# A change to a kernel

A Trainium2 kernel in raw Bass for eight cores. Each change is traced through the code before it is run; then its result is given, and at the end why.

## The inputs

From the reference program:

~~~python
D_MODEL = 1024
BATCH = 16
SEQ = 2048
DEPTH = 2
A_HEADS = 8
A_NOPE = 64
A_ROPE = 32
A_V = 64
A_Q_LORA = 256
A_KV_LORA = 128
ROPE_THETA = 10000.0
Q_BLOCK = 128
B_HEADS = 8
B_HEAD_DIM = 64
B_GROUPS = ((128, 1), (512, 4), (2048, 16))
C_HEADS = 8
C_KV_HEADS = 2
C_HEAD_DIM = 64
C_RADIUS = 128
N_BUCKETS = 32
MAX_DISTANCE = 1024
D_FF_DENSE = 2816
N_EXPERTS = 8
TOP_K = 2
D_FF_EXPERT = 3584
N_BRANCH = 3
EPS = 1e-6
NEG_INF = -1e30
A_COLS = A_Q_LORA + A_KV_LORA + A_ROPE
B_COLS = 3 * B_HEADS * B_HEAD_DIM
C_COLS = (C_HEADS + 2 * C_KV_HEADS) * C_HEAD_DIM
G_COLS = N_BRANCH * D_MODEL
IN_COLS = A_COLS + B_COLS + C_COLS + G_COLS
kernel_name = 'hybrid_gated_mla_dilated_swa_moe_encoder'
def setup_inputs(seed: int = 0) -> dict:
    key = jax.random.key(seed)
    ks = iter(jax.random.split(key, 32))
    n_dense = (DEPTH + 1) // 2
    n_moe = DEPTH // 2
    L = DEPTH
    def nrm(shape, scale):
        return jax.random.normal(next(ks), shape, jnp.float32) * scale
    def gain(shape):
        return 1.0 + nrm(shape, 0.05)
    return {
        'x': nrm((BATCH, SEQ, D_MODEL), 1.0),
        'norm1_g': gain((L, D_MODEL)),
        'w_in': nrm((L, D_MODEL, IN_COLS), D_MODEL ** -0.5),
        'q_norm_g': gain((L, A_Q_LORA)),
        'w_uq': nrm((L, A_Q_LORA, A_HEADS * (A_NOPE + A_ROPE)), A_Q_LORA ** -0.5),
        'kv_norm_g': gain((L, A_KV_LORA)),
        'w_ukv': nrm((L, A_KV_LORA, A_HEADS * (A_NOPE + A_V)), A_KV_LORA ** -0.5),
        'sink_logit': nrm((L, C_HEADS), 0.5),
        'rel_bias': nrm((N_BUCKETS, B_HEADS + C_HEADS), 0.5),
        'w_branch_a': nrm((L, A_HEADS * A_V, D_MODEL), (A_HEADS * A_V) ** -0.5),
        'w_branch_b': nrm((L, B_HEADS * B_HEAD_DIM, D_MODEL), (B_HEADS * B_HEAD_DIM) ** -0.5),
        'w_branch_c': nrm((L, C_HEADS * C_HEAD_DIM, D_MODEL), (C_HEADS * C_HEAD_DIM) ** -0.5),
        'w_out': nrm((L, D_MODEL, D_MODEL), D_MODEL ** -0.5),
        'norm2_g': gain((L, D_MODEL)),
        'ffn_w_gate': nrm((n_dense, D_MODEL, D_FF_DENSE), D_MODEL ** -0.5),
        'ffn_w_up': nrm((n_dense, D_MODEL, D_FF_DENSE), D_MODEL ** -0.5),
        'ffn_w_down': nrm((n_dense, D_FF_DENSE, D_MODEL), D_FF_DENSE ** -0.5),
        'router_w': nrm((n_moe, D_MODEL, N_EXPERTS), D_MODEL ** -0.5),
        'exp_w_gate': nrm((n_moe, N_EXPERTS, D_MODEL, D_FF_EXPERT), D_MODEL ** -0.5),
        'exp_w_up': nrm((n_moe, N_EXPERTS, D_MODEL, D_FF_EXPERT), D_MODEL ** -0.5),
        'exp_w_down': nrm((n_moe, N_EXPERTS, D_FF_EXPERT, D_MODEL), D_FF_EXPERT ** -0.5),
        'final_g': gain((D_MODEL,)),
    }
~~~

## The kernel

This version passes the check below. Parts that the changes do not touch are left out, as marked.

~~~python
import math
from contextlib import ExitStack
import numpy as np
import concourse.bass as bass
import concourse.mybir as mybir
from concourse.bass_utils import run_bass_kernel_spmd
F32 = mybir.dt.float32
BF16 = mybir.dt.bfloat16
I32 = mybir.dt.int32
AF = mybir.ActivationFunctionType
ALU = mybir.AluOpType
AX = mybir.AxisListType
S = 2048
D = 1024
KC = 8
NT = 4
TW = 512
NL = 2
A_COLS = 416
B0 = 416
C0 = 1952
G0 = 2720
IN_COLS = 5792
DFF = 2816
NE = 8
DFE = 3584
GW = 2048
EPS = 1e-6
NCORES = 8
NSEQ = 2
ENGS = ["pe", "act", "dve", "pool", "sp"]
SEM_ROLL = 24000
ARENA_GROUPS = ("Y", "A")
NG = DFE // 512
NTOK = NSEQ * S
BLK = 512
NBLK = NTOK * 2 // BLK + NE - 1
NPAD = NBLK - NTOK * 2 // BLK
TROWS = NE * NTOK + NPAD * BLK
XROWS = NTOK + BLK
RC_W8, RC_I, RC_B, RC_EO, RC_GP, RC_P = 0, 8, 16, 40, 48, 56
EVAC = "dve"
class Slot:
    def __init__(self, prog, name):
        self.sem = prog._new_sem("s_" + name)
        self.count = 0
class Prog:
# ... lines 48 to 61 left out
    def _new_sem(self, name):
        s = self.stack.enter_context(self.nc.semaphore(name))
        self.sems.append(s)
        return len(self.sems) - 1
# ... lines 66 to 85 left out
        for tok, kind in deps:
# ... lines 87 to 96 left out
    def _update(self, tok, reads, writes):
# ... lines 98 to 108 left out
        for k in writes:
            self.state[k] = [tok, []]
    def do_fence(self, groups):
        best = {}
        for g in groups:
            for t in self.fence.get(g, ()):
                if t[0] not in best or best[t[0]][1] < t[1]:
                    best[t[0]] = t
        dead = [k for k in self.state if k[0] in groups]
        for k in dead:
            st = self.state.pop(k)
            toks = list(st[1])
            if st[0] is not None:
                toks.append(st[0])
            for t in toks:
                if t[0] not in best or best[t[0]][1] < t[1]:
                    best[t[0]] = t
        for g in groups:
            self.fence[g] = list(best.values())
    def op(self, eng, fn, reads=(), writes=()):
        waits = self._deps(eng, reads, writes)
        if self.eng_cnt[eng] >= SEM_ROLL:
            self.nroll += 1
            self.eng_sem[eng] = self._new_sem("e_%s_%d" % (eng, self.nroll))
            self.eng_cnt[eng] = 0
        self.eng_cnt[eng] += 1
        tok = (self.eng_sem[eng], self.eng_cnt[eng], eng, False)
        self.ops[eng].append((fn, waits, self.eng_sem[eng], 1))
        self._update(tok, reads, writes)
    def dma(self, eng, fn, slot, reads=(), writes=()):
        waits = self._deps(eng, reads, writes)
        slot.count += 16
        tok = (slot.sem, slot.count, eng, True)
        self.ops[eng].append((fn, waits, slot.sem, 16))
        self._update(tok, reads, writes)
    def wait_all(self, eng, keys):
        waits = self._deps(eng, keys, ())
        self.ops[eng].append((None, waits, None, 0))
# ... lines 147 to 151 left out
            def run(e, lst):
                for fn, waits, semid, inc in lst:
                    for (sid, val) in waits:
                        e.wait_ge(sems[sid], val)
                    if fn is None:
                        continue
                    fn(e).then_inc(sems[semid], inc)
            @block.tensor
            def _(e):
                run(e, ops["pe"])
            @block.scalar
            def _(e):
                run(e, ops["act"])
            @block.vector
            def _(e):
                run(e, ops["dve"])
            @block.gpsimd
            def _(e):
                run(e, ops["pool"])
            @block.sync
            def _(e):
                run(e, ops["sp"])
def _t5_bucket(rel):
    nb = 16
    max_exact = 8
    ret = np.where(rel > 0, nb, 0)
    n = np.abs(rel)
    nf = np.maximum(n, 1).astype(np.float32)
    large = max_exact + (np.log(nf / np.float32(max_exact)) / np.float32(math.log(1024 / max_exact))
                         * np.float32(nb - max_exact)).astype(np.int32)
    large = np.minimum(large, nb - 1)
    return ret + np.where(n < max_exact, n, large)
def _const_tables():
    half = 16
# ... lines 186 to 196 left out
    mult = np.zeros((16, 4, 512), np.float32)
# ... lines 198 to 201 left out
    mult = mult.reshape(16, GW)
    ident = np.eye(128, dtype=np.float32)
    return rope, oh, mult, ident
def build(nseq=NSEQ, dbg=None, stop=99, do_tables=True, xp=0, flags=()):
    nc = bass.Bass("TRN2", target_bir_lowering=False)
    def din(name, shape, dt=F32):
        return nc.dram_tensor(name, list(shape), dt, kind="ExternalInput").ap()
# ... lines 209 to 223 left out
    c_tri_d = din("c_tri", [128, 128])
    c_tok_d = din("c_tok", [128, NTOK // 128], I32)
    c_tab_d = din("c_tab", [TROWS // 4, 8], I32)
    c_gbc_d = din("c_gbc", [2, 128, D])
    gains_d = din("gains", [128, 40])
    qg_d = din("qg", [128, 4])
    kvg_d = din("kvg", [128, 2])
    sinkb_d = din("sinkb", [128, 16])
    c_rope_d = din("c_rope", [128, S])
    c_oh_d = din("c_oh", [32, GW])
    c_mult_d = din("c_mult", [16, GW])
    c_ident_d = din("c_ident", [128, 128])
    out_d = nc.dram_tensor("out", [nseq, S, D], F32, kind="ExternalOutput").ap()
    ebf_d = [nc.dram_tensor("ebf%d" % i, [NE * NG * 128, 4096], BF16, kind="Internal").ap() for i in range(3)]
    tab_d = nc.dram_tensor("tab", [TROWS // 4, 8], I32, kind="Internal").ap()
    tab_rows = bass.AP(tab_d.tensor, 0, [[2, TROWS], [1, 2]])
    xres_d = nc.dram_tensor("xres", [XROWS, D], F32, kind="Internal").ap()
    h2_d = nc.dram_tensor("h2", [XROWS, D], BF16, kind="Internal").ap()
    out_flat = bass.AP(out_d.tensor, 0, [[D, nseq * S], [1, D]])
    gtab_d = nc.dram_tensor("gtab", [16, GW], BF16, kind="Internal").ap()
    tabb_d = nc.dram_tensor("tabb", [128, 8 * 640], BF16, kind="Internal").ap()
    tabc_d = nc.dram_tensor("tabc", [128, 8 * 384], BF16, kind="Internal").ap()
    vb_d = nc.dram_tensor("vb", [S, 768], BF16, kind="Internal").ap()
    dbg_d = None
    if dbg is not None:
        dbg_d = nc.dram_tensor("dbg", [128, 12 * S], BF16, kind="ExternalOutput").ap()
    with ExitStack() as st:
        P = Prog(nc, st)
        def sb(name, shape, dt):
            return st.enter_context(nc.sbuf_tensor(name, list(shape), dt))
        xT = sb("xT", [128, KC, S], F32)
        hT = sb("hT", [128, KC, S], BF16)
        arena = sb("arena", [128, 49152], BF16)
        wx = sb("wx", [128, 7168], BF16)
        ident = sb("ident", [128, 128], F32)
        onesb = sb("onesb", [128, 128], BF16)
        cst = sb("cst", [128, 8], F32)
        csum = sb("csum", [128, 8], F32)
        gains = sb("gains_sb", [128, 40], F32)
# ... lines 263 to 265 left out
        psall = st.enter_context(nc.psum_tensor("ps", [128, 4096], F32))
        ps = [psall[:, i * 512:(i + 1) * 512] for i in range(8)]
        def cv(off, n, dt=BF16):
            if dt == BF16:
                return arena[:, off:off + n]
            return arena[:, off:off + 2 * n].bitcast(F32)
        slots = {}
        def slot(name):
            if name not in slots:
                slots[name] = Slot(P, name)
            return slots[name]
        PSK = [("PS", i) for i in range(8)]
        def mm(out, lhsT, rhs, start, stop, reads, writes):
            P.op("pe", lambda e: e.matmul(out, lhsT=lhsT, rhs=rhs, start=start, stop=stop), reads, writes)
        def tr(out, in_, reads, writes):
            P.op("pe", lambda e: e.transpose(out, in_, ident[:]), reads, writes)
        def act(out, in_, func, reads, writes, scale=None, bias=None, accum=None):
            kw = {}
            if accum is not None:
                kw["accum_out"] = accum
            if scale is not None:
                kw["scale"] = scale
            if bias is not None:
                kw["bias"] = bias
            P.op("act", lambda e: e.activation(out=out, in_=in_, func=func, **kw), reads, writes)
        def cp(eng, out, in_, reads, writes):
            if eng == "act":
                P.op("act", lambda e: e.activation(out=out, in_=in_, func=AF.Copy), reads, writes)
            else:
                P.op(eng, lambda e: e.tensor_copy(out=out, in_=in_), reads, writes)
        def tt(out, in0, in1, op, reads, writes, eng="dve"):
            P.op(eng, lambda e: e.tensor_tensor(out=out, in0=in0, in1=in1, op=op), reads, writes)
        def ts(out, in0, s1, op0, reads, writes, s2=None, op1=None, eng="dve"):
            if op1 is None:
                P.op(eng, lambda e: e.tensor_scalar(out=out, in0=in0, scalar1=s1, scalar2=None, op0=op0), reads, writes)
            else:
                P.op(eng, lambda e: e.tensor_scalar(out=out, in0=in0, scalar1=s1, scalar2=s2, op0=op0, op1=op1),
                     reads, writes)
        def stt(out, in0, scalar, in1, op0, op1, reads, writes):
            P.op("dve", lambda e: e.scalar_tensor_tensor(out=out, in0=in0, scalar=scalar, in1=in1, op0=op0, op1=op1),
                 reads, writes)
        def recip(out, in_, reads, writes):
            P.op("dve", lambda e: e.reciprocal(out=out, in_=in_), reads, writes)
        def memset(eng, ap, val, writes):
            P.op(eng, lambda e: e.memset(ap, val), (), writes)
        def dma(eng, out, in_, sl, reads, writes):
            P.dma(eng, lambda e: e.dma_start(out=out, in_=in_), sl, reads, writes)
        def gather(out, src, idx, sl, reads, writes):
            P.dma("pool", lambda e: e.indirect_dma_start(out=out, out_offset=None, in_=src,
                                                         in_offset=bass.IndirectOffsetOnAxis(ap=idx, axis=0)), sl, reads, writes)
        def scatter(dst, idx, in_, sl, reads, writes, add):
            kw = dict(compute_op=ALU.add) if add else {}
            P.dma("pool", lambda e: e.indirect_dma_start(out=dst, out_offset=bass.IndirectOffsetOnAxis(ap=idx, axis=0),
                                                         in_=in_, in_offset=None, **kw), sl, reads, writes)
        exp_src = [exp_wg_d, exp_wu_d, exp_wd_d]
        precast_todo = [(w, e * NG + g) for e in range(NE) for g in range(NG) for w in range(3)]
        def precast(n):
            for _ in range(n):
                if precast_todo:
                    w, r = precast_todo.pop(0)
                    src = exp_src[w][r * 128:(r + 1) * 128, :].rearrange("p (a c) -> (p a) c", c=2048)
                    dst = ebf_d[w][r * 128:(r + 1) * 128, :].rearrange("p (a c) -> (p a) c", c=2048)
                    dma("pool", dst, src, slot("pre"), [], [("D", "ebf", w, r)])
        def fence():
            P.do_fence(ARENA_GROUPS)
# ... lines 331 to 380 left out
        U = 24576
# ... lines 382 to 385 left out
        SB = [0, 1, 2, 7]
        rd = cv(U + 13824, 512, F32)
        dtmp = cv(U + 14848, 512, F32)
        R = U + 15872
        TOP = 40960
# ... lines 391 to 393 left out
        RT = TOP + 6144
        def rmsnorm_tile(t, gcol, out_fn, out_keys_fn, nbank):
            tsl = slice(t * TW, (t + 1) * TW)
            xk = [("X", kc, t) for kc in range(KC)]
            act(sq, xT[:, :, tsl], AF.Square, xk, [("A", "sq")])
            for kc in range(KC):
                mm(ps[nbank][:, :], onesb[:], sq[:, kc, :], kc == 0, kc == KC - 1,
                   [("A", "sq"), ("C", "onesb")], [PSK[nbank]])
            act(sd, ps[nbank][:, :], AF.Sqrt, [PSK[nbank], ("C", "cst")], [("A", "sd")], scale=1.0 / D, bias=cst[:, 0:1])
            recip(rstd, sd, [("A", "sd")], [("A", "rstd")])
            for kc in range(KC):
                stt(out_fn(kc), xT[:, kc, tsl], gains[:, gcol + kc:gcol + kc + 1], rstd, ALU.mult, ALU.mult,
                    [("X", kc, t), ("A", "rstd"), ("C", "gains")], out_keys_fn(kc))
        def norm_to_h(gcol):
            for t in range(NT):
                tsl = slice(t * TW, (t + 1) * TW)
                rmsnorm_tile(t, gcol, lambda kc: hT[:, kc, tsl], lambda kc: [("H", kc, t)], 2 + (t % 2))
        def attention(Q, K, V, scale, h, qkeys, kkeys, vkey, ychunk0, fillers=()):
# ... lines 412 to 415 left out
            DEPTH = 3
# ... lines 417 to 426 left out
            def finalize(qt):
                qsl = slice(qt * TW, (qt + 1) * TW)
                ob = 3 + (qt % 2)
                recip(rd[nr, :], ps[ob][dr, :], [PSK[ob]], [("A", "rd")])
                tt(yT[nr, chunk, qsl], ps[ob][nr, :], rd[nr, :], ALU.mult, [PSK[ob], ("A", "rd")],
                   [("Y", chunk, qt, parity)])
            def pv_one():
                pb_, pkb, pqt, first, last = queue.pop(0)
                ob = 3 + (pqt % 2)
                mm(ps[ob][:, :], V[:, pkb, :], Pt[pb_], first, last, [("A", "Pt", pb_), vkey], [PSK[ob]])
                if last:
                    finalize(pqt)
# ... lines 439 to 456 left out
        def mixer_a(l):
# ... lines 458 to 525 left out
            def proj_chunks(h):
# ... lines 527 to 529 left out
                def mk_t(t):
                    def f():
                        tsl = slice(t * TW, (t + 1) * TW)
                        for kc in range(2):
                            mm(ps[5][:, :], Wq[:, kc, h, :], qnT[:, kc, tsl], kc == 0, kc == 1,
                               [("A", "Wq"), ("Y", "qnT", kc, t)], [PSK[5]])
                        tt(Qb[hb][:, tsl], ps[5][:, :], rope[:, tsl], ALU.mult, [PSK[5], ("Y", "rope")], [("A", "Q", hb, t)])
                        mm(ps[5][0:64, :], Wkv[:, h * 128:h * 128 + 64], kvnT[:, tsl], True, True,
                           [("A", "Wkv"), ("Y", "kvnT", t)], [PSK[5]])
                        cp(EVAC, Kb[hb][0:64, tsl], ps[5][0:64, :], [PSK[5]], [("A", "K", hb, t)])
                    return f
                def mk_v(half):
                    def f():
                        bank = 6
                        pv = ps[bank][:, :].rearrange("p (b c) -> p b c", b=8)
                        for j in range(8):
                            tb = half * 8 + j
                            mm(pv[:, j, :], kvnT[:, tb * 128:(tb + 1) * 128], Wkv[:, h * 128 + 64:h * 128 + 128], True, True,
                               [("A", "Wkv"), ("Y", "kvnT", tb // 4)], [PSK[bank]])
                        cp(EVAC, Vb[hb][:, half * 8:half * 8 + 8, voff:voff + 64], pv, [PSK[bank]], [("A", "V", hb)])
                    return f
# ... lines 551 to 563 left out
        def mixer_b(l):
# ... lines 565 to 576 left out
            def load_pair(pp):
                i = pp % 2
                for w in range(2):
                    c0 = B0 + w * 512 + pp * 128
                    dma("pool", Wqk[i][:, :, w * 128:(w + 1) * 128], win[:, :, c0:c0 + 128], slot("Wqk%d_%d" % (i, w)), [], [("W", "Wqk", i, w)])
                dma("sp", tabs[i].rearrange("p h c -> p (h c)"), tabb_d[:, pp * 1280:(pp + 1) * 1280], slot("tabl%d" % i), [("D", "tabb")], [("Y", "tabs", i)])
            def load_v(pp):
                i = pp % 2
                for r in range(4):
                    for o in range(3):
                        if o == 0:
                            src = bass.AP(vb_d.tensor, r * 512 * 768 + pp * 192, [[768, 128], [128 * 768, 4], [1, 192]])
                        elif o == 1:
                            src = bass.AP(vb_d.tensor, r * 768 + pp * 192, [[4 * 768, 128], [512 * 768, 4], [1, 192]])
                        else:
                            src = bass.AP(vb_d.tensor, r * 768 + pp * 192, [[16 * 768, 128], [4 * 768, 4], [1, 192]])
                        dma("sp", Vp[i][:, o, r * 4:r * 4 + 4, :], src, slot("Vp%d_%d_%d" % (i, o, r)), vbk, [("A", "Vp", i, o, r)])
# ... lines 594 to 596 left out
                def mk(w, t):
                    def f():
                        tsl = slice(t * TW, (t + 1) * TW)
                        for kc in range(KC):
                            mm(ps[7][:, :], Wqk[i][:, kc, w * 128:(w + 1) * 128], hT[:, kc, tsl], kc == 0, kc == KC - 1,
                               [("W", "Wqk", i, w), ("H", kc, t)], [PSK[7]])
                        if w == 0:
                            dst = Qp[i][:, 64:2112].rearrange("p (r a) -> p r a", r=4)[:, :, t * 128:(t + 1) * 128]
                            cp("dve", dst, ps[7].rearrange("p (a r) -> p r a", r=4), [PSK[7]], [("A", "Q", i, t)])
                        else:
                            cp("dve", Kp[i][:, tsl], ps[7], [PSK[7]], [("A", "K", i, t)])
                    return f
# ... lines 609 to 612 left out
            def head_steps(h):
# ... lines 614 to 617 left out
                Q, K, V = Qp[i], Kp[i], Vp[i]
# ... lines 619 to 655 left out
            def finalize(h):
                nr = slice(64 * (h % 2), 64 * (h % 2) + 64)
                dr = slice(64 - 64 * (h % 2), 128 - 64 * (h % 2))
                chunk = 4 + h // 2
                for r in range(4):
                    rd_ = rdb[r % 2]
                    act(rd_[nr, :], ps[r][dr, :], AF.Ln, [PSK[r]], [("W", "rdb", r % 2)])
                    act(rd_[nr, :], rd_[nr, :], AF.Exp, [("W", "rdb", r % 2)], [("W", "rdb", r % 2)], scale=-1.0)
                    tt(yT[nr, chunk, r::4], ps[r][nr, :], rd_[nr, :], ALU.mult, [PSK[r], ("W", "rdb", r % 2)],
                       [("Y", chunk, r, h % 2)])
            queue = []
            def pv_one():
                h, b, pv, last = queue.pop(0)
                i = (h // 2) % 2
                for n_, (o, v, r, oc, pc, first) in enumerate(pv):
                    mm(ps[r][:, oc], v, Pb[b][:, pc], first, last and n_ >= len(pv) - 4,
                       [("A", "Pb", b)] + [("A", "Vp", i, o, x) for x in range(4)], [PSK[r]])
                if last:
                    finalize(h)
# ... lines 675 to 724 left out
            def load_q(q):
                for w in range(2):
                    c0 = C0 + (q + 4 * w) * 64
                    dma("pool", Wq[q % 2][:, :, w * 64:(w + 1) * 64], win[:, :, c0:c0 + 64], slot("Wcq%d_%d" % (q % 2, w)), [], [("A", "Wcq", q % 2, w)])
            def proj_q(q):
                i = q % 2
                def mk(t):
                    def f():
                        for kc in range(KC):
                            mm(ps[7][:, :], Wq[i][:, kc, :], hT[:, kc, t * TW:(t + 1) * TW], kc == 0, kc == KC - 1,
                               [("A", "Wcq", i, 0), ("A", "Wcq", i, 1), ("H", kc, t)], [PSK[7]])
                        cp("dve", Qc[i][:, 128 + t * TW:128 + (t + 1) * TW], ps[7][:, :], [PSK[7]], [("A", "Q", i, t)])
                    return f
                return [mk(t) for t in range(NT)]
            def mk_k(t):
                for kc in range(KC):
                    mm(ps[6][:, :], Wkv[:, kc, 0:128], hT[:, kc, t * TW:(t + 1) * TW], kc == 0, kc == KC - 1,
                       [("A", "Wkvc"), ("H", kc, t)], [PSK[6]])
                cp("act", Kc[:, t * TW:(t + 1) * TW], ps[6][:, :], [PSK[6]], [("A", "K", t)])
            def mk_v(b4):
                bank = 4 + b4 % 2
                for j in range(4):
                    tb = 4 * b4 + j
                    for kc in range(KC):
                        mm(ps[bank][:, j * 128:(j + 1) * 128], hT[:, kc, tb * 128:(tb + 1) * 128], Wkv[:, kc, 128:256], kc == 0, kc == KC - 1,
                           [("A", "Wkvc"), ("H", kc, b4)], [PSK[bank]])
                cp("act", Vc[:, b4 * 4:b4 * 4 + 4, :].rearrange("p b (x c) -> p b x c", x=3)[:, :, 0::2, :],
                   ps[bank].rearrange("p (b w c) -> p b w c", b=4, w=2), [PSK[bank]], [("A", "V", b4)])
# ... lines 753 to 758 left out
            def finalize(h, t, bank, n):
                nr = slice(64 * (h % 2), 64 * (h % 2) + 64)
                ni = slice(64 * (h // 4), 64 * (h // 4) + 64)
                di = slice(64 - 64 * (h // 4), 128 - 64 * (h // 4))
                chunk = 8 + h // 2
                col = l * 8 + h
                rd_ = rdc[n % 2]
                rk = ("A", "rdc", n % 2)
                act(rd_[ni, :], ps[bank][di, :], AF.Ln, [PSK[bank], ("C", "esink")], [rk], bias=esink[di, col:col + 1])
                act(rd_[ni, :], rd_[ni, :], AF.Exp, [rk], [rk], scale=-1.0)
                tt(yT[nr, chunk, t * TW:(t + 1) * TW], ps[bank][ni, :], rd_[ni, :], ALU.mult, [PSK[bank], rk], [("Y", chunk, t, h % 2)])
# ... lines 770 to 885 left out
        def ffn_groups(wg_ap, wu_ap, wd_ap, dff, gcount):
            WG = [cv(i * 4096, 4096).rearrange("p (k c) -> p k c", k=8) for i in range(2)]
            WU = [cv(8192 + i * 4096, 4096).rearrange("p (k c) -> p k c", k=8) for i in range(2)]
            WD = [cv(16384 + i * 4096, 4096).rearrange("p (j c) -> p j c", j=4) for i in range(2)]
# ... lines 890 to 928 left out
        def ffn_dense(l):
            norm_to_h(l * 16 + 8)
            fence()
            ffn_groups(ffn_wg_d[0], ffn_wu_d[0], ffn_wd_d[0], DFF, [0])
# ... lines 933 to 938 left out
        def park(s):
# ... lines 940 to 950 left out
            m1, m2, dd, ee, d1, d2, mw = [sm[:, i, :] for i in range(7)]
            ent = [arena[:, 24240 + i * 32:24272 + i * 32].bitcast(I32).rearrange("p (j k c) -> p j k c", j=4, k=2) for i in range(4)]
            dix = [arena[:, 24400 + i * 16:24416 + i * 16].bitcast(I32).rearrange("p (k j) -> p k j", k=2) for i in range(4)]
            zrow = cv(24480, D)
            dma("sp", wrg, router_d[0].rearrange("(k p) e -> p k e", p=128), slot("wr"), [], [("A", "wr")])
            dma("sp", rtc, c_rt_d, slot("c_rt"), [], [("A", "rtc")])
            dma("sp", ctok, c_tok_d, slot("c_tok"), [], [("A", "ctok")])
            dma("sp", gbc, c_gbc_d[0], slot("gbc"), [], [("A", "gbc")])
            dma("pool", tri, c_tri_d, slot("c_tri"), [], [("A", "tri")])
            for kc in range(KC):
                ts(wrg[:, kc, :], wrg[:, kc, :], gains[:, 24 + kc:25 + kc], ALU.mult, [("A", "wr"), ("C", "gains")], [("A", "wrg", kc)])
            if s == 0:
                memset("pool", zrow, 0.0, [("A", "zrow")])
                for i in range(BLK // 128):
                    r0 = NTOK + i * 128
                    dma("sp", h2_d[r0:r0 + 128, :], zrow, slot("zrow"), [("A", "zrow")], [("D", "h2", r0 // 128)])
            def w8(n):
                return rtc[:, RC_W8:RC_W8 + 8].unsqueeze(1).broadcast_to([128, n, 8])
            def bc(ap):
                return ap.unsqueeze(2).broadcast_to([128, 4, 8])
            def first_max(src, mx, oh, skey, mkey, okey):
                P.op("dve", lambda e: e.tensor_reduce(out=mx, in_=src, axis=AX.X, op=ALU.max), [skey], [mkey])
                tt(tmp, src, bc(mx), ALU.is_equal, [skey, mkey], [("A", "rtmp")])
                tt(tmp, tmp, w8(4), ALU.mult, [("A", "rtmp"), ("A", "rtc")], [("A", "rtmp")])
                P.op("dve", lambda e: e.tensor_reduce(out=mw, in_=tmp, axis=AX.X, op=ALU.max), [("A", "rtmp")], [("A", "mw")])
                tt(oh, tmp, bc(mw), ALU.is_equal, [("A", "rtmp"), ("A", "mw")], [okey])
            for t in range(NT):
                ti = t % 2
                for j in range(4):
                    tb = t * 4 + j
                    xi = ti * 4 + j
                    tok0 = s * S + tb * 128
                    tsl = slice(tb * 128, (tb + 1) * 128)
                    for half in range(2):
                        bank = (2 * tb + half) % 4
                        pv = ps[bank][:, :].rearrange("p (k c) -> p k c", k=4)
# ... lines 987 to 1026 left out
                for j in range(4):
                    prev = csum[:] if j == 0 else Cf[:, j - 1, :]
                    pk = ("C", "csum") if j == 0 else ("A", "Cf", j - 1)
                    cp("dve", Cv[:, j, :], prev, [pk], [("A", "Cb")])
                    tt(Cf[:, j, :], prev, Mv[:, j, :], ALU.add, [pk, ("A", "Mb")], [("A", "Cf", j)])
                cp("dve", csum[:], Cf[:, 3, :], [("A", "Cf", 3)], [("C", "csum")])
                rb = 4 + ti
                mm(ps[rb][:, 0:32], tri, Mb, True, False, [("A", "tri"), ("A", "Mb")], [PSK[rb]])
                mm(ps[rb][:, 0:32], onesb[:], Cb, False, True, [("C", "onesb"), ("A", "Cb")], [PSK[rb]])
                tt(rk, ps[rb][:, 0:32].rearrange("p (j e) -> p j e", j=4),
                   rtc[:, RC_EO:RC_EO + 8].unsqueeze(1).broadcast_to([128, 4, 8]), ALU.add, [PSK[rb], ("A", "rtc")], [("A", "rk")])
                for k, (oh, ok, dk) in enumerate(((oh1, ("A", "oh1"), d1), (oh2, ("A", "oh2"), d2))):
                    tt(tmp, rk, oh, ALU.mult, [("A", "rk"), ok], [("A", "rtmp")])
                    P.op("dve", lambda e, dk=dk: e.tensor_reduce(out=dk, in_=tmp, axis=AX.X, op=ALU.add), [("A", "rtmp")], [("A", "d", k)])
                    cp("dve", dix[t][:, k, :], dk, [("A", "d", k)], [("A", "dix", t)])
                for j in range(4):
                    for k in range(2):
                        scatter(tab_rows, dix[t][:, k, j:j + 1], ent[t][:, j, k, :], slot("scat"),
                                [("A", "dix", t), ("A", "ent", t), ("D", "tab")], [("D", "tab", s, t, j, k)], False)
        def moe_blocks():
            P.do_fence(("X", "H", "Y", "A", "M"))
            dma("sp", rtc, c_rt_d, slot("c_rt"), [], [("A", "rtc")])
            cp("act", identb, ident[:], [("C", "ident")], [("A", "identb")])
            xb = xT[:].rearrange("p k s -> p (k s)").bitcast(BF16)
            hb = hT[:].rearrange("p k s -> p (k s)")
            WG = [xb[:, i * 4096:(i + 1) * 4096].rearrange("p (k c) -> p k c", k=8) for i in range(3)]
            WU = [xb[:, 12288 + i * 4096:12288 + (i + 1) * 4096].rearrange("p (k c) -> p k c", k=8) for i in range(3)]
            hgT = [xb[:, 24576 + i * 4096:24576 + (i + 1) * 4096].rearrange("p (k c) -> p k c", k=8) for i in range(2)]
            actb = hb[:, 0:14336].rearrange("p (j s) -> p j s", j=28)
            sgt = [hb[:, 14336 + i * 512:14848 + i * 512] for i in range(2)]
            WD = [cv(g * 4096, 4096).rearrange("p (j c) -> p j c", j=4) for g in range(NG)]
            hg = [cv(28672 + i * 4096, 4096).rearrange("p (j c) -> p j c", j=4) for i in range(2)]
            osb = [cv(36864 + i * 2048, D, F32) for i in range(4)]
            B = 45056
            cnt = cv(B, 8, F32)
            nbl = cv(B + 16, 8, F32)
            bend = cv(B + 32, 8, F32)
            c3 = cv(B + 48, 64, F32).rearrange("p (a b) -> p a b", a=8)
            cmp_ = cv(B + 176, NBLK * 8, F32).rearrange("p (b e) -> p b e", b=NBLK)
            eb = cv(B + 560, NBLK, F32)
            bs = cv(B + 608, NBLK, F32)
            xw = cv(B + 656, NBLK * NG, F32).rearrange("p (b g) -> p b g", b=NBLK)
            ixw = arena[:, B + 980:B + 980 + 2 * NBLK * NG].bitcast(I32).rearrange("p (b g) -> p b g", b=NBLK)
            ixt = arena[:, B + 1304:B + 1304 + 2 * NBLK].bitcast(I32)
            ent = [arena[:, B + 1360 + i * 16:B + 1376 + i * 16].bitcast(I32).rearrange("p (j c) -> p j c", j=4) for i in range(3)]
            def red(out, in_, op, reads, writes):
                P.op("dve", lambda e: e.tensor_reduce(out=out, in_=in_, axis=AX.X, op=op), reads, writes)
            cb = cv(B + 1420, 8)
            cp("dve", cb, csum[:], [("C", "csum")], [("M", "cb")])
            mm(ps[0][:, 0:8], onesb[:], cb, True, True, [("C", "onesb"), ("M", "cb")], [PSK[0]])
            cp("dve", cnt, ps[0][:, 0:8], [PSK[0]], [("M", "cnt")])
            tt(c3, cnt.unsqueeze(2).broadcast_to([128, 8, 8]), rtc[:, RC_I:RC_I + 8].unsqueeze(1).broadcast_to([128, 8, 8]),
               ALU.is_gt, [("M", "cnt"), ("A", "rtc")], [("M", "c3")])
            red(nbl, c3, ALU.add, [("M", "c3")], [("M", "nbl")])
            cp("dve", bend[:, 0:1], nbl[:, 0:1], [("M", "nbl")], [("M", "bend")])
            for e in range(1, NE):
                tt(bend[:, e:e + 1], bend[:, e - 1:e], nbl[:, e:e + 1], ALU.add, [("M", "nbl"), ("M", "bend")], [("M", "bend")])
            bio = rtc[:, RC_B:RC_B + NBLK]
            tt(cmp_, bio.unsqueeze(2).broadcast_to([128, NBLK, 8]), bend.unsqueeze(1).broadcast_to([128, NBLK, 8]), ALU.is_ge,
               [("M", "bend"), ("A", "rtc")], [("M", "cmp")])
            red(eb, cmp_, ALU.add, [("M", "cmp")], [("M", "eb")])
            tt(cmp_, cmp_, nbl.unsqueeze(1).broadcast_to([128, NBLK, 8]), ALU.mult, [("M", "cmp"), ("M", "nbl")], [("M", "cmp")])
            red(bs, cmp_, ALU.add, [("M", "cmp")], [("M", "bs")])
            tt(bs, bio, bs, ALU.subtract, [("M", "bs"), ("A", "rtc")], [("M", "bs")])
            ts(bs, bs, BLK / 4.0, ALU.mult, [("M", "bs"), ("A", "rtc")], [("M", "bs")], s2=rtc[:, RC_P:RC_P + 1], op1=ALU.add)
            stt(bs, eb, NTOK / 4.0, bs, ALU.mult, ALU.add, [("M", "eb"), ("M", "bs")], [("M", "bs")])
            cp("dve", ixt, bs, [("M", "bs")], [("M", "ixt")])
            ts(eb, eb, NE - 1.0, ALU.min, [("M", "eb")], [("M", "eb")], s2=NG * 128.0, op1=ALU.mult)
# ... lines 1095 to 1100 left out
            def load_w(T):
                b, g = divmod(T, NG)
                if b >= NBLK:
                    return
                i = T % 3
                for w, buf, nm in ((0, WG, "WG"), (1, WU, "WU")):
                    gather(buf[i].rearrange("p k c -> p (k c)"), ebf_d[w], ixw[:, b, g:g + 1], slot("%s%d" % (nm, i)),
                           [("M", "ixw"), ebk[w]], [("M", nm, i)])
            def load_d(b, g):
                gather(WD[g].rearrange("p j c -> p (j c)"), ebf_d[2], ixw[:, b, g:g + 1], slot("WD%d" % g),
                       [("M", "ixw"), ebk[2]], [("M", "WD", g)])
            def load_h(b):
                ei = b % 3
                hi = b % 2
                gather(ent[ei].rearrange("p j c -> p (j c)"), tab_d, ixt[:, b:b + 1], slot("ent%d" % ei),
                       [("M", "ixt"), ("D", "tab")] + (tabk if b == 0 else []), [("M", "ent", ei)])
                for j in range(4):
                    gather(hg[hi][:, j, :], h2_d, ent[ei][:, j, 0:1], slot("hg%d_%d" % (hi, j)),
                           [("M", "ent", ei)] + (h2k if b == 0 else []), [("M", "hg", hi, j)])
            def transp(b):
                hi = b % 2
                for kc2 in range(4):
                    bank = 4 + kc2
                    pv = ps[bank][:, :].bitcast(BF16).rearrange("p (k c) -> p k c", k=2)
                    for k2 in range(2):
                        kc = kc2 * 2 + k2
                        for j in range(4):
                            o = pv[:, k2, j * 128:(j + 1) * 128]
                            i_ = hg[hi][:, j, kc * 128:(kc + 1) * 128]
                            P.op("pe", lambda e, o=o, i_=i_: e.transpose(o, i_, identb), [("M", "hg", hi, j), ("A", "identb")], [PSK[bank]])
                    cp("act" if kc2 % 2 else "dve", hgT[hi][:, kc2 * 2:kc2 * 2 + 2, :], pv, [PSK[bank]], [("M", "hgT", hi, kc2)])
            load_h(0)
            for T in range(3):
                load_w(T)
            transp(0)
            n = 0
            osbn = 0
            for b in range(NBLK):
                hi = b % 2
                ei = b % 3
                for g in range(NG):
                    T = b * NG + g
# ... lines 1143 to 1148 left out
                               [("M", "WG", wi), ("M", "hgT", hi, kc // 2)], [PSK[gb]])
                        for kc in range(KC):
                            mm(ps[2 + gb][:, :], WU[wi][:, kc, j * 128:(j + 1) * 128], hgT[hi][:, kc, :], kc == 0, kc == KC - 1,
                               [("M", "WU", wi), ("M", "hgT", hi, kc // 2)], [PSK[2 + gb]])
                        act(sgt[gb], ps[gb][:, :], AF.Silu, [PSK[gb]], [("M", "sgt", gb)])
                        tt(actb[:, g * 4 + j, :], ps[2 + gb][:, :], sgt[gb], ALU.mult, [PSK[2 + gb], ("M", "sgt", gb)],
                           [("M", "act", g * 4 + j)])
                    load_d(b, g)
                    load_w(T + 3)
                    if g == 2 and b + 1 < NBLK:
                        load_h(b + 1)
                if b + 1 < NBLK:
                    transp(b + 1)
                for tb in range(4):
                    oi = osbn % 4
                    osbn += 1
                    for half in range(2):
                        ob = 4 + (2 * tb + half) % 4
                        for j in range(28):
                            mm(ps[ob][:, :], actb[:, j, tb * 128:(tb + 1) * 128], WD[j // 4][:, j % 4, half * 512:(half + 1) * 512],
                               j == 0, j == 27, [("M", "act", j), ("M", "WD", j // 4)], [PSK[ob]])
                        ts(osb[oi][:, half * 512:(half + 1) * 512], ps[ob][:, :], ent[ei].bitcast(F32)[:, tb, 1:2], ALU.mult,
                           [PSK[ob], ("M", "ent", ei)], [("M", "osb", oi, half)])
                    rd_ = [("M", "osb", oi, 0), ("M", "osb", oi, 1), ("M", "ent", ei)]
                    if b == 0:
                        rd_ += [("D", "xres", i) for i in range(NTOK // 128)]
                    else:
                        rd_ += [("D", "xr", b - 1, i) for i in range(4)]
                    scatter(xres_d, ent[ei][:, tb, 0:1], osb[oi], slot("add%d" % oi), rd_, [("D", "xr", b, tb)], True)
        def finish():
            P.do_fence(("X", "H", "Y", "A", "M"))
            gbc = cv(0, D, F32)
            xt = [cv(2048 + i * 2048, D, F32) for i in range(8)]
            ot = [cv(18432 + i * 2048, D, F32) for i in range(4)]
            junk = cv(26624, D)
            ss = cv(27648, 32, F32)
            dma("sp", gbc, c_gbc_d[1], slot("gbc"), [], [("A", "gbc")])
            xrk = [("D", "xr", b, i) for b in range(NBLK) for i in range(4)]
            nb = NTOK // 128
            for tb in range(nb):
                dma("sp", xt[tb % 8], xres_d[tb * 128:(tb + 1) * 128, :], slot("xt%d" % (tb % 8)), xrk if tb == 0 else [], [("A", "xt", tb % 8)])
                act(junk, xt[tb % 8], AF.Square, [("A", "xt", tb % 8)], [("A", "junk"), ("A", "ss", tb)], accum=ss[:, tb:tb + 1])
                act(ss[:, tb:tb + 1], ss[:, tb:tb + 1], AF.Sqrt, [("A", "ss", tb), ("C", "cst")], [("A", "ss", tb)], scale=1.0 / D, bias=cst[:, 0:1])
                recip(ss[:, tb:tb + 1], ss[:, tb:tb + 1], [("A", "ss", tb)], [("A", "ss", tb)])
                stt(ot[tb % 4], xt[tb % 8], ss[:, tb:tb + 1], gbc, ALU.mult, ALU.mult, [("A", "xt", tb % 8), ("A", "ss", tb), ("A", "gbc")],
                    [("A", "ot", tb % 4)])
                q = "act" if tb % 2 else "sp"
                dma(q, out_flat[tb * 128:(tb + 1) * 128, :], ot[tb % 4], slot("out%d" % (tb % 4)), [("A", "ot", tb % 4)], [("D", "out", tb)])
        for s in range(nseq):
            fence()
            xs = [cv(i * 2048, 1024, F32) for i in range(2)]
            for tb in range(16):
                bi = tb % 2
                dma("sp", xs[bi], x_d[s, tb * 128:(tb + 1) * 128, :], slot("xs%d" % bi), [], [("A", "xs", bi)])
                for half in range(2):
                    bank = (2 * tb + half) % 2
                    pv = ps[bank][:, :].rearrange("p (k c) -> p k c", k=4)
                    for k4 in range(4):
                        kc = half * 4 + k4
                        tr(pv[:, k4, :], xs[bi][:, kc * 128:(kc + 1) * 128], [("A", "xs", bi), ("C", "ident")], [PSK[bank]])
                    cp("act" if half == 0 else "dve", xT[:, half * 4:half * 4 + 4, tb * 128:(tb + 1) * 128], pv, [PSK[bank]],
                       [("X", half * 4 + k4, tb // 4) for k4 in range(4)])
            for l in range(NL):
                base = l * 10
# ... lines 1213 to 1220 left out
                if stop >= base + 3:
                    mixer_b(l)
                    fence()
                P.do_fence(("W",))
                if stop >= base + 4:
                    mixer_c(l)
# ... lines 1227 to 1231 left out
                    gate_phase(l)
                    fence()
                if stop >= base + 6:
                    if l % 2 == 0:
                        ffn_dense(l)
                    else:
                        park(s)
                    fence()
        moe_blocks()
        finish()
        final_keys = [("D", "out", tb) for tb in range(NTOK // 128)]
        if dbg is not None:
            final_keys.append(("D", "dbg"))
        P.wait_all("sp", final_keys)
        P.emit()
    return nc
class KeyList(tuple):
    pass
def _flat(keys):
    out = []
    for k in keys:
        if isinstance(k, KeyList):
            out.extend(k)
        else:
            out.append(k)
    return out
def _host_consts(inp):
    rope, oh, mult, ident = _const_tables()
# ... lines 1260 to 1282 left out
    gbc = np.stack([np.broadcast_to(np.asarray(g, np.float32)[None, :], (128, D))
                    for g in (inp["norm2_g"][1], inp["final_g"])])
    return dict(c_rt=rt, c_tri=tri, c_tok=tok, c_tab=np.ascontiguousarray(tab.reshape(TROWS // 4, 8)),
                c_gbc=np.ascontiguousarray(gbc), gains=gains, qg=qg, kvg=kvg, sinkb=sinkb, c_rope=rope, c_oh=oh, c_mult=mult, c_ident=ident)
_W_NAMES = ["w_in", "w_uq", "w_ukv", "rel_bias", "w_branch_a", "w_branch_b", "w_branch_c", "w_out",
            "ffn_w_gate", "ffn_w_up", "ffn_w_down", "router_w"]
def kernel(**inputs):
    inp = {k: np.asarray(v) for k, v in inputs.items()}
    consts = _host_consts(inp)
    shared = {k: np.ascontiguousarray(inp[k], dtype=np.float32) for k in _W_NAMES}
    shared.update(consts)
    for k in ("exp_w_gate", "exp_w_up"):
        w = np.asarray(inp[k][0], np.float32).reshape(NE, 8, 128, NG, 512)
        shared[k] = np.ascontiguousarray(w.transpose(0, 3, 2, 1, 4)).reshape(NE * NG * 128, 4096)
    w = np.asarray(inp["exp_w_down"][0], np.float32).reshape(NE, NG, 4, 128, D)
    shared["exp_w_down"] = np.ascontiguousarray(w.transpose(0, 1, 3, 2, 4)).reshape(NE * NG * 128, 4096)
    x = np.ascontiguousarray(inp["x"], dtype=np.float32)
    nc = build(NSEQ)
    in_maps = []
    for c in range(NCORES):
        m = dict(shared)
        m["x"] = x[c * NSEQ:(c + 1) * NSEQ]
        in_maps.append(m)
    res = run_bass_kernel_spmd(nc, in_maps, core_ids=list(range(NCORES)))
    out = np.concatenate([np.asarray(r["out"]) for r in res.results], axis=0)
    return out.astype(np.float32)
~~~

## The check

Each version is built for the chip and then run in the instruction-level simulator with its race detector on. The run must end, and the outputs must be finite and agree with the reference within bounds. A version can fail by a data race, a semaphore race, a deadlock, NaN or inf, wrong values, a read of memory that it has not written, or a refusal by the build. The simulator fills memory that was never written with NaN and refuses most reads of bytes that still belong to an earlier tile.

## Change 1, to the kernel above

~~~diff
--- before.py
+++ after.py
@@ -233,13 +233,12 @@
     c_oh_d = din("c_oh", [32, GW])
     c_mult_d = din("c_mult", [16, GW])
     c_ident_d = din("c_ident", [128, 128])
-    out_d = nc.dram_tensor("out", [nseq, S, D], F32, kind="ExternalOutput").ap()
+    out_d = nc.dram_tensor("out", [XROWS, D], F32, kind="ExternalOutput").ap()
     ebf_d = [nc.dram_tensor("ebf%d" % i, [NE * NG * 128, 4096], BF16, kind="Internal").ap() for i in range(3)]
     tab_d = nc.dram_tensor("tab", [TROWS // 4, 8], I32, kind="Internal").ap()
     tab_rows = bass.AP(tab_d.tensor, 0, [[2, TROWS], [1, 2]])
     xres_d = nc.dram_tensor("xres", [XROWS, D], F32, kind="Internal").ap()
     h2_d = nc.dram_tensor("h2", [XROWS, D], BF16, kind="Internal").ap()
-    out_flat = bass.AP(out_d.tensor, 0, [[D, nseq * S], [1, D]])
     gtab_d = nc.dram_tensor("gtab", [16, GW], BF16, kind="Internal").ap()
     tabb_d = nc.dram_tensor("tabb", [128, 8 * 640], BF16, kind="Internal").ap()
     tabc_d = nc.dram_tensor("tabc", [128, 8 * 384], BF16, kind="Internal").ap()
@@ -1044,7 +1043,7 @@
                         scatter(tab_rows, dix[t][:, k, j:j + 1], ent[t][:, j, k, :], slot("scat"),
                                 [("A", "dix", t), ("A", "ent", t), ("D", "tab")], [("D", "tab", s, t, j, k)], False)
         def moe_blocks():
-            P.do_fence(("X", "H", "Y", "A", "M"))
+            P.do_fence(("X", "H", "Y", "A", "W", "M"))
             dma("sp", rtc, c_rt_d, slot("c_rt"), [], [("A", "rtc")])
             cp("act", identb, ident[:], [("C", "ident")], [("A", "identb")])
             xb = xT[:].rearrange("p k s -> p (k s)").bitcast(BF16)
@@ -1057,6 +1056,10 @@
             WD = [cv(g * 4096, 4096).rearrange("p (j c) -> p j c", j=4) for g in range(NG)]
             hg = [cv(28672 + i * 4096, 4096).rearrange("p (j c) -> p j c", j=4) for i in range(2)]
             osb = [cv(36864 + i * 2048, D, F32) for i in range(4)]
+            xrow = [wx[:, i * 2048:(i + 1) * 2048].bitcast(F32) for i in range(2)]
+            gbc = wx[:, 4096:6144].bitcast(F32)
+            junk = wx[:, 6144:7168]
+            dma("sp", gbc, c_gbc_d[1], slot("gbc"), [], [("M", "gbc")])
             B = 45056
             cnt = cv(B, 8, F32)
             nbl = cv(B + 16, 8, F32)
@@ -1072,6 +1075,7 @@
             def red(out, in_, op, reads, writes):
                 P.op("dve", lambda e: e.tensor_reduce(out=out, in_=in_, axis=AX.X, op=op), reads, writes)
             cb = cv(B + 1420, 8)
+            fss = [cv(B + 1432 + i * 2, 1, F32) for i in range(2)]
             cp("dve", cb, csum[:], [("C", "csum")], [("M", "cb")])
             mm(ps[0][:, 0:8], onesb[:], cb, True, True, [("C", "onesb"), ("M", "cb")], [PSK[0]])
             cp("dve", cnt, ps[0][:, 0:8], [PSK[0]], [("M", "cnt")])
@@ -1117,6 +1121,12 @@
                 for j in range(4):
                     gather(hg[hi][:, j, :], h2_d, ent[ei][:, j, 0:1], slot("hg%d_%d" % (hi, j)),
                            [("M", "ent", ei)] + (h2k if b == 0 else []), [("M", "hg", hi, j)])
+            def load_x(b):
+                ei = b % 3
+                rd_ = [("D", "xres", i) for i in range(NTOK // 128)] if b == 0 else [("D", "xr", b - 1, i) for i in range(4)]
+                for tb in range(4):
+                    gather(osb[tb], xres_d, ent[ei][:, tb, 0:1], slot("xg%d" % tb), [("M", "ent", ei)] + rd_,
+                           [("M", "osb", tb, 0), ("M", "osb", tb, 1)])
             def transp(b):
                 hi = b % 2
                 for kc2 in range(4):
@@ -1155,6 +1165,8 @@
                            [("M", "act", g * 4 + j)])
                     load_d(b, g)
                     load_w(T + 3)
+                    if g == 3:
+                        load_x(b)
                     if g == 2 and b + 1 < NBLK:
                         load_h(b + 1)
                 if b + 1 < NBLK:
@@ -1167,33 +1179,19 @@
                         for j in range(28):
                             mm(ps[ob][:, :], actb[:, j, tb * 128:(tb + 1) * 128], WD[j // 4][:, j % 4, half * 512:(half + 1) * 512],
                                j == 0, j == 27, [("M", "act", j), ("M", "WD", j // 4)], [PSK[ob]])
-                        ts(osb[oi][:, half * 512:(half + 1) * 512], ps[ob][:, :], ent[ei].bitcast(F32)[:, tb, 1:2], ALU.mult,
-                           [PSK[ob], ("M", "ent", ei)], [("M", "osb", oi, half)])
-                    rd_ = [("M", "osb", oi, 0), ("M", "osb", oi, 1), ("M", "ent", ei)]
-                    if b == 0:
-                        rd_ += [("D", "xres", i) for i in range(NTOK // 128)]
-                    else:
-                        rd_ += [("D", "xr", b - 1, i) for i in range(4)]
-                    scatter(xres_d, ent[ei][:, tb, 0:1], osb[oi], slot("add%d" % oi), rd_, [("D", "xr", b, tb)], True)
-        def finish():
-            P.do_fence(("X", "H", "Y", "A", "M"))
-            gbc = cv(0, D, F32)
-            xt = [cv(2048 + i * 2048, D, F32) for i in range(8)]
-            ot = [cv(18432 + i * 2048, D, F32) for i in range(4)]
-            junk = cv(26624, D)
-            ss = cv(27648, 32, F32)
-            dma("sp", gbc, c_gbc_d[1], slot("gbc"), [], [("A", "gbc")])
-            xrk = [("D", "xr", b, i) for b in range(NBLK) for i in range(4)]
-            nb = NTOK // 128
-            for tb in range(nb):
-                dma("sp", xt[tb % 8], xres_d[tb * 128:(tb + 1) * 128, :], slot("xt%d" % (tb % 8)), xrk if tb == 0 else [], [("A", "xt", tb % 8)])
-                act(junk, xt[tb % 8], AF.Square, [("A", "xt", tb % 8)], [("A", "junk"), ("A", "ss", tb)], accum=ss[:, tb:tb + 1])
-                act(ss[:, tb:tb + 1], ss[:, tb:tb + 1], AF.Sqrt, [("A", "ss", tb), ("C", "cst")], [("A", "ss", tb)], scale=1.0 / D, bias=cst[:, 0:1])
-                recip(ss[:, tb:tb + 1], ss[:, tb:tb + 1], [("A", "ss", tb)], [("A", "ss", tb)])
-                stt(ot[tb % 4], xt[tb % 8], ss[:, tb:tb + 1], gbc, ALU.mult, ALU.mult, [("A", "xt", tb % 8), ("A", "ss", tb), ("A", "gbc")],
-                    [("A", "ot", tb % 4)])
-                q = "act" if tb % 2 else "sp"
-                dma(q, out_flat[tb * 128:(tb + 1) * 128, :], ot[tb % 4], slot("out%d" % (tb % 4)), [("A", "ot", tb % 4)], [("D", "out", tb)])
+                        osl = slice(half * 512, (half + 1) * 512)
+                        stt(osb[oi][:, osl], ps[ob][:, :], ent[ei].bitcast(F32)[:, tb, 1:2], osb[oi][:, osl], ALU.mult, ALU.add,
+                            [PSK[ob], ("M", "ent", ei), ("M", "osb", oi, 0), ("M", "osb", oi, 1)], [("M", "osb", oi, half)])
+                    ok = [("M", "osb", oi, 0), ("M", "osb", oi, 1)]
+                    xi = osbn % 2
+                    act(junk, osb[oi], AF.Square, ok, [("M", "junk"), ("M", "fss", xi)], accum=fss[xi])
+                    act(fss[xi], fss[xi], AF.Sqrt, [("M", "fss", xi), ("C", "cst")], [("M", "fss", xi)], scale=1.0 / D, bias=cst[:, 0:1])
+                    recip(fss[xi], fss[xi], [("M", "fss", xi)], [("M", "fss", xi)])
+                    stt(xrow[xi], osb[oi], fss[xi], gbc, ALU.mult, ALU.mult, ok + [("M", "fss", xi), ("M", "gbc")], [("M", "xrow", xi)])
+                    scatter(xres_d, ent[ei][:, tb, 0:1], osb[oi], slot("add%d" % oi), ok + [("M", "ent", ei)], [("D", "xr", b, tb)], False)
+                    prev = [("D", "out", b - 1, i) for i in range(4)] if b else []
+                    scatter(out_d, ent[ei][:, tb, 0:1], xrow[xi], slot("fin%d" % xi), [("M", "xrow", xi), ("M", "ent", ei)] + prev,
+                            [("D", "out", b, tb)], False)
         for s in range(nseq):
             fence()
             xs = [cv(i * 2048, 1024, F32) for i in range(2)]
@@ -1238,8 +1236,7 @@
                         park(s)
                     fence()
         moe_blocks()
-        finish()
-        final_keys = [("D", "out", tb) for tb in range(NTOK // 128)]
+        final_keys = [("D", "out", b, tb) for b in range(NBLK) for tb in range(4)]
         if dbg is not None:
             final_keys.append(("D", "dbg"))
         P.wait_all("sp", final_keys)
@@ -1304,5 +1301,5 @@
         m["x"] = x[c * NSEQ:(c + 1) * NSEQ]
         in_maps.append(m)
     res = run_bass_kernel_spmd(nc, in_maps, core_ids=list(range(NCORES)))
-    out = np.concatenate([np.asarray(r["out"]) for r in res.results], axis=0)
+    out = np.concatenate([np.asarray(r["out"])[:NTOK].reshape(NSEQ, S, D) for r in res.results], axis=0)
     return out.astype(np.float32)
~~~

### Trace

1. Hunks in order.
 - `out_d` becomes `[XROWS, D]`, with XROWS = 4096 + 512 = 4608; `out_flat` goes.
 - The `moe_blocks` fence gains group "W".
 - New views of `wx`: `xrow` 0..4096, `gbc` 4096..6144, `junk` 6144..7168, plus a DMA of the final gain.
 - `fss`, two fp32 columns at arena B+1432 and B+1434.
 - `load_x(b)`: four gathers from `xres_d` into `osb[tb]`, slots `xg0..3`, called at g == 3.
 - The block tail: `stt` adds the product onto `osb`, then Square, Sqrt, reciprocal and `stt` into `xrow`, a plain scatter to `xres_d`, and a plain scatter to `out_d` on slots `fin0/1`. `finish` is removed.
 - `final_keys` now name (b, tb), and the host slices `[:NTOK]`.

2. Space and aliasing. `wx` has 7168 columns and the last view ends at 7168. B = 45056, so `fss` occupies columns 46488..46492; `cb` ends at 45056+1428 = 46484 and `ent` at 46464. Both `fss` addresses are 4-byte aligned. The placement of `identb` and `rtc` is in left-out lines, so overlap with those is not judged. The former tenants of `wx` carry "W" keys where printed, and `P.do_fence(("X", "H", "Y", "A", "W", "M"))` folds their tokens into the "M" fence. How `_deps` consults that fence is left out.

3. Operand rules. `stt(osb..., ps[ob], ent scalar, osb..., mult, add)` has one PSUM input and one SBUF input, which is within the Trainium skill's limit of one PSUM tensor input on the Vector engine. Its output is fp32 in SBUF. `act(junk, osb[oi], AF.Square, ..., accum=fss[xi])` has 1024 columns in and 1024 in `junk`. All of these start at partition 0.

4. Could a wait be lost on `osb`? For b=1, `load_x(1)` writes keys ("M","osb",tb,0/1). The earlier readers are Square, the `xrow` `stt` and the `xres` scatter of b=0, so the gather waits on all of them. It also reads ("D","xr",0,0..3), hence every `xres` scatter of block 0 has landed. For b=22 the same holds with b-1 = 21. Block b-2 is covered transitively, because the scatter of b-1 carries `osb` data gathered after xr b-2.

5. Does the scatter of tb=0 race with the gather of tb=3 in the same block? A block holds one expert, and a token goes to an expert at most once, so real rows are disjoint. The pad rows' values come from `c_tab`, built in left-out lines; 512 trash rows for a 512-row block fit distinct rows, but that is not shown.

6. Slots `fin0/1`. `osbn` is incremented before `xi = osbn % 2`, so tb = 0,1,2,3 give xi = 1,0,1,0. The tb=2 `xrow[1]` write waits for the tb=0 scatter that reads it, so `fin1` has one DMA in flight. `add%d` is protected likewise by `osb`. `xg%d` is protected because the next gather follows consumers of the previous one.

7. Is the last write of each output row the complete one? A token lies in two experts' blocks, b1 < b2. At b1 the row is normalised from a partial sum; at b2 it is rewritten. `prev = [("D", "out", b - 1, i) for i in range(4)]` orders them, and transitively over intermediate blocks. The `xres` value at b2 includes b1's term by step 4. Real rows come out right.

8. Deadlock? The pool queue at block b, g=3 waits on block b-1's scatters, already issued on that queue, and on DVE/ACT work fed by PE matmuls that precede block b's own. No wait points forward.

9. Who writes every byte that `load_x` reads? `ent[ei][:, tb, 0:1]` includes pad entries. NBLK = 8192/512 + 7 = 23 blocks, hence 11776 slots for 8192 assignments: 3584 slots are pads on any routing. Pads name rows at or above NTOK: XROWS = NTOK + BLK exists for these, and `park` zeroes `h2_d` there (`r0 = NTOK + i * 128`). For `xres_d` the only keys that block 0's gather reads are `("D","xres",i) for i in range(NTOK // 128)`, so rows 0..4095. No printed line writes `xres_d` rows 4096..4607 before the first gather; part of `park` is left out, but the zeroing block shown covers only `h2`.

10. What did the passing code do with those rows? Its `scatter(..., True)` accumulated into them by DMA, and `finish` read only `tb * 128` below NTOK. The stale contents thus never reached an engine. That DMA's read of unwritten rows did not fail the check, so a DMA read alone does not appear to be refused.

11. What happens now? The gather brings NaN rows into `osb[tb]` for pad partitions. The pad's expert product is finite, since `h2` is zero there. `stt` computes product × weight + NaN = NaN. Square, its accumulator, Sqrt, reciprocal and `xrow` are NaN in those partitions, and the scatter then writes NaN into `out_d` rows 4096 and up, an ExternalOutput. The partitions are independent, so real rows stay clean, and `[:NTOK]` hides the trash rows from the returned array only. No line closes this.

12. Remaining places. The host reshape `[:NTOK].reshape(NSEQ, S, D)` is the right shape. `final_keys` cover 23 × 4 scatters. Slot `gbc` was last used in `park`, before the fence.

13. Weighing. Ordering, space and real-row values hold. The fault is the read of never-written `xres` pad rows, certain on every schedule since 3584 pads always exist. It should show as NaN in the Vector and Scalar results and in the tail of `out`, unless an unseen line fills those rows or only the sliced array is checked. Because the accumulate read passed before, NaN on the way is the likelier first report over a refused read.

Verdict before the run: it produces NaN or inf (chance of passing: 25 in 100).

### Result

The version produced NaN or inf.

~~~text
NonfiniteError: xres has 129024 nan elements, 98.4375% of the runs that the gather moves
~~~

## Trying a fix

Steps 9 and 11 found it: `load_x` gathers `xres` rows from NTOK up, which nothing wrote. 129024 elements are 126 × 1024, so 126 of one gather's 128 rows (98.4375%) are pads. The repair zeroes those rows in `park` and makes block 0 wait for them.

~~~diff
--- before.py
+++ after.py
@@ -964,4 +964,7 @@
                     r0 = NTOK + i * 128
                     dma("sp", h2_d[r0:r0 + 128, :], zrow, slot("zrow"), [("A", "zrow")], [("D", "h2", r0 // 128)])
+                    for half in range(2):
+                        dma("sp", xres_d[r0:r0 + 128, half * 512:(half + 1) * 512], zrow.bitcast(F32), slot("zx"),
+                            [("A", "zrow")], [("D", "xres", r0 // 128)])
             def w8(n):
                 return rtc[:, RC_W8:RC_W8 + 8].unsqueeze(1).broadcast_to([128, n, 8])
@@ -1124,5 +1127,5 @@
             def load_x(b):
                 ei = b % 3
-                rd_ = [("D", "xres", i) for i in range(NTOK // 128)] if b == 0 else [("D", "xr", b - 1, i) for i in range(4)]
+                rd_ = [("D", "xres", i) for i in range(XROWS // 128)] if b == 0 else [("D", "xr", b - 1, i) for i in range(4)]
                 for tb in range(4):
                     gather(osb[tb], xres_d, ent[ei][:, tb, 0:1], slot("xg%d" % tb), [("M", "ent", ei)] + rd_,
~~~

`zrow` holds 1024 bf16 zeros, which are 512 fp32 zeros, so two DMAs fill each row. Eight DMAs bring the new slot `zx` to 128, and block 0 waits for keys 0..35. The separate slot leaves the `zrow` counts alone. Risks are pad rows that are not distinct within a block, and trash rows of `out` that some routings may leave unwritten; both look small beside the certain NaN. Chance of passing: 81 in 100.

The patched version passed the check.

The run confirms that zeroing the pad rows of `xres_d`, with block 0's gather waiting for it, cures the fault; it was not run on a chip. It gives up no part of the change. The two halves share one key, so the second DMA also waits for the first, an order not needed. The patch leaves the tail of `out_d` alone: a pad row that no entry names stays unwritten there, and the host drops it.

## Why change 1 failed

The rule comes from the message: the gather may not move NaN. Before the change these rows were protected by their use: `scatter(..., True)` accumulated into them, and `finish` read only rows below NTOK.

On a chip (not run) the stale values would stay in their own partitions and go back to trash rows, which `[:NTOK]` drops; the returned rows would be unharmed.

The trace in hindsight. The verdict was right. Step 9 decided it: pad rows gathered from `xres_d` with no writer.

Step 10 is false in "a DMA read alone does not appear to be refused": the report is about what the gather itself moves. Only the accumulating scatter had escaped.

Step 13 is false in "should show as NaN in the Vector and Scalar results and in the tail of `out`": the report came earlier, at the gather's source, so step 11's chain was not what the check reported.

The recounted numbers hold: 3584 pads, `fss` at 46488..46492, `xi` 1,0,1,0. That the gathered rows had no writer rested on left-out parts of `park`, and the first result settles it. The pass of the patched version agrees with the other ordering steps for the routing that was run; it does not prove them for every routing.

To carry over. When an accumulating scatter into padded rows becomes gather, add and write back, check that every pad row the indices can name is initialised in that tensor and that the gather waits on that write. Zeroing a sibling tensor's pads, here `h2_d`, does not cover it.
